# A change to a kernel

A Trainium2 kernel in raw Bass. Each change is traced through the code before it is run; then its result is given, and at the end why.

## The inputs

From the reference program:

~~~python
D_MODEL = 1024
BATCH = 1
SEQ = 256
DEPTH = 2
DEC_BATCH = 1
DEC_SEQ = 64
PAST_LEN = 128
CHUNK = 64
WINDOW = 128
HEAD_DIM = 64
SWA_HEADS = 8
SWA_KV_HEADS = 2
FOX_HEADS = 8
D_FF = 2816
CONV_W = 3
ROPE_THETA = 10000.0
Q_BLOCK = 128
LN_EPS = 1e-5
NEG = -1e30
ALPHA = (2.0 * DEPTH) ** 0.25
BETA = (8.0 * DEPTH) ** -0.25
SWA_Q = SWA_HEADS * HEAD_DIM
SWA_KV = SWA_KV_HEADS * HEAD_DIM
FOX_W = FOX_HEADS * HEAD_DIM
SIZES = [SWA_Q, SWA_KV, SWA_KV, FOX_W, FOX_W, FOX_W, FOX_HEADS, D_MODEL, D_MODEL]
SPLIT_AT = [int(v) for v in np.cumsum(SIZES)[:-1]]
D_IN = int(sum(SIZES))
V_COLS = [(SWA_Q + SWA_KV, SWA_Q + 2 * SWA_KV), (SWA_Q + 2 * SWA_KV + 2 * FOX_W, SWA_Q + 2 * SWA_KV + 3 * FOX_W)]
SCALE = HEAD_DIM ** -0.5
kernel_name = 'hybrid_swa_sink_fox_convffn_stream_step'
_drawn_inputs = setup_inputs
def setup_inputs(seed: int = 0) -> dict:
    key = jax.random.key(seed)
    ks = jax.random.split(key, 32)
    f32 = jnp.float32
    nrm = lambda k, shape, s: jax.random.normal(k, shape, f32) * s
    swa_rows = min(WINDOW, PAST_LEN)
    col_scale = jnp.ones((D_IN,), f32)
    for lo, hi in V_COLS:
        col_scale = col_scale.at[lo:hi].set(BETA)
    return {
        'x_prompt': nrm(ks[0], (BATCH, SEQ, D_MODEL), 1.0),
        'x_sample': nrm(ks[1], (DEC_BATCH, DEC_SEQ, D_MODEL), 1.0),
        'cache_swa_k': nrm(ks[2], (DEPTH, DEC_BATCH, swa_rows, SWA_KV_HEADS, HEAD_DIM), 1.0),
        'cache_swa_v': nrm(ks[3], (DEPTH, DEC_BATCH, swa_rows, SWA_KV_HEADS, HEAD_DIM), 1.0),
        'cache_fox_k': nrm(ks[4], (DEPTH, DEC_BATCH, PAST_LEN, FOX_HEADS, HEAD_DIM), 1.0),
        'cache_fox_v': nrm(ks[5], (DEPTH, DEC_BATCH, PAST_LEN, FOX_HEADS, HEAD_DIM), 1.0),
        'cache_fox_logf': jax.nn.log_sigmoid(1.0 + nrm(ks[6], (DEPTH, DEC_BATCH, PAST_LEN, FOX_HEADS), 1.0)),
        'state_conv': nrm(ks[7], (DEPTH, DEC_BATCH, CONV_W - 1, D_FF), 1.0),
        'w_in': nrm(ks[8], (DEPTH, D_MODEL, D_IN), D_MODEL ** -0.5) * col_scale,
        'b_f': 1.0 + nrm(ks[9], (DEPTH, FOX_HEADS), 0.1),
        'attn_sink': nrm(ks[10], (DEPTH, SWA_HEADS), 0.1),
        'w_pa': nrm(ks[11], (DEPTH, SWA_Q, D_MODEL), SWA_Q ** -0.5),
        'w_pb': nrm(ks[12], (DEPTH, FOX_W, D_MODEL), FOX_W ** -0.5),
        'w_o': nrm(ks[13], (DEPTH, D_MODEL, D_MODEL), D_MODEL ** -0.5) * BETA,
        'ln1_g': 1.0 + nrm(ks[14], (DEPTH, D_MODEL), 0.02),
        'ln1_b': nrm(ks[15], (DEPTH, D_MODEL), 0.02),
        'w_gate': nrm(ks[16], (DEPTH, D_MODEL, D_FF), D_MODEL ** -0.5),
        'w_up': nrm(ks[17], (DEPTH, D_MODEL, D_FF), D_MODEL ** -0.5) * BETA,
        'conv_w': nrm(ks[18], (DEPTH, CONV_W, D_FF), CONV_W ** -0.5),
        'conv_b': nrm(ks[19], (DEPTH, D_FF), 0.01),
        'w_down': nrm(ks[20], (DEPTH, D_FF, D_MODEL), D_FF ** -0.5) * BETA,
        'ln2_g': 1.0 + nrm(ks[21], (DEPTH, D_MODEL), 0.02),
        'ln2_b': nrm(ks[22], (DEPTH, D_MODEL), 0.02),
    }
def setup_inputs(seed=0):
    import zlib
    import numpy as np
    out = dict(_drawn_inputs(seed))
    spreads = {}
    factors = {'cache_fox_k': 4.098,
     'cache_fox_v': 2.743,
     'cache_fox_logf': 8.0,
     'state_conv': 3.173,
     'attn_sink': 64.0,
     'conv_b': 35.562}
    for name, (base, spread) in spreads.items():
        noise = np.random.default_rng([zlib.crc32(name.encode()), seed]).standard_normal(out[name].shape)
        drawn = base * np.exp(spread * noise) if base else spread * noise
        out[name] = __import__('jax').numpy.asarray(drawn.astype(out[name].dtype))
    for name, factor in factors.items():
        out[name] = (out[name] * factor).astype(out[name].dtype)
    return out
~~~

## The kernel

This version passes the check below. Parts that the changes do not touch are left out, as marked.

~~~python
from contextlib import ExitStack
import numpy as np
import concourse.bass as bass
from concourse import mybir
P = 128
F32, F32R, BF16 = mybir.dt.float32, mybir.dt.float32r, mybir.dt.bfloat16
ALU = mybir.AluOpType
ACT = mybir.ActivationFunctionType
AX = mybir.AxisListType
DM, TP, TS, DEPTH, PAST = 1024, 256, 64, 2, 128
HD, DFF, CONV = 64, 2816, 3
CHUNK = 64
# ... lines 13 to 17 left out
TOK = TP + TS
KC = DM // P
FT = DFF // P
KEYS = TOK + PAST
KV = 10
NH = 8
PAIRS = 8
C_QA, C_KA, C_VA, C_QB, C_KB, C_VB, C_F, C_GA, C_GB = 0, 512, 640, 768, 1280, 1792, 2304, 2312, 3336
P_STATE, P_CW, P_CB = 0, 2 * FT, 5 * FT
# ... lines 27 to 29 left out
ROWS_A = 5 * FT
ROWS_B = P_ALL - ROWS_A
CF_ID, CF_ROT, CF_MEAN, CF_COS, CF_SIN = 0, 128, 256, 384, 384 + TOK
CF_ALL = CF_SIN + TOK
CB_ID, CB_FOX, CB_SWA, CB_SMP, CB_SEL, CB_SELS = 0, 128, 512, 896, 1088, 1088 + NH * P
CB_ALL = CB_SELS + 4 * P
SLOTS = 4
# ... lines 37 to 50 left out
UNITS = unit_list()
NU = len(UNITS)
AHEAD = 3
DOWN_CHUNKS = [(0, 8), (8, 15), (15, FT)]
AT = {u[:2] + ((u[2],) if u[0] == "down" else ()): n for n, u in enumerate(UNITS) if u}
# ... lines 56 to 72 left out
TILE = {t: n for n, t in enumerate(TILES)}
# ... lines 74 to 77 left out
    kind, i = tile
    return AT[("pab", i)] if kind in ("pa", "pb") else AT[("down", i, 2)] if kind == "down" else AT[tile]
SCHEDULE = {}
def at_unit(u, *step):
    SCHEDULE.setdefault(u, []).append(step)
# ... lines 83 to 95 left out
for _t in range(8):
    at_unit(9 + _t + (_t >= 4), "kv", 2 + _t)
for _p in range(PAIRS):
    _a = 8 + 3 * _p
    at_unit(_a, "scores", _p)
    at_unit(_a + 1, "soften", _p)
    at_unit(_a + 2, "turn", _p)
# ... lines 103 to 122 stand in the diff
STORES_KV = 8
def constants():
    f = np.zeros((P, CF_ALL), np.float32)
    f[:, CF_ID:CF_ID + P] = np.eye(P)
    for m in range(P):
        f[m + 32 if m % 64 < 32 else m - 32, CF_ROT + m] = -1.0 if m % 64 < 32 else 1.0
    f[:, CF_MEAN:CF_MEAN + P] = 1.0 / DM
    half = HD // 2
# ... lines 131 to 140 left out
    back = 2 * CHUNK
# ... lines 142 to 154 left out
def build(nc, A, O):
    (y_prompt, y_sample, p_swa_k, p_swa_v, p_fox_k, p_fox_v, p_logf, p_conv,
     s_swa_k, s_swa_v, s_fox_k, s_fox_v, s_logf, s_conv) = O
    with ExitStack() as ctx:
        def sb(name, shape, dt=F32):
            return ctx.enter_context(nc.sbuf_tensor(name, shape, dt))
        def sem(name):
            return ctx.enter_context(nc.semaphore(name))
# ... lines 163 to 165 left out
        xT = sb("xT", [P, KC, TOK])
        act_hi = sb("act_hi", [P, KC, TOK], F32R)
        act_lo = sb("act_lo", [P, KC, TOK], F32R)
        arena0 = (nc.sbuf_base + 31) // 32 * 32
        sb("arena", [P, 2 * FT * TOK])
        def within(name, first, shape, dt=F32):
# ... lines 172 to 180 left out
        gates = sb("gates", [P, 2 * KC, TOK])
        kcache = sb("kcache", [P, 5 * P])
        vcache = sb("vcache", [P, 5 * P])
        cf = sb("cf", [P, CF_ALL])
        cb = sb("cb", [P, CB_ALL], BF16)
        rows_a = sb("rows_a", [ROWS_A, P])
        rows_b = sb("rows_b", [ROWS_B, P])
        par = sb("par", [P, P_ALL])
        lf_cache = sb("lf_cache", [P, NH])
        b_f = sb("b_f", [NH, 1])
        sinks = sb("sinks", [P, NH])
# ... lines 192 to 205 left out
        roped_b = sb("roped_b", [P, TOK])
        probs = sb("probs", [P, 2, 960])
# ... lines 208 to 211 left out
        rden = sb("rden", [P, PAIRS, 5])
        EXT = TOK + 4
        a_ext = sb("a_ext", [P, 2, EXT])
        conv = sb("conv", [P, 2, EXT - 2])
        hf = stage
        tails = sb("tails", [P, 4 * FT])
# ... lines 218 to 225 stand in the diff
        id32, rot = cf[:, CF_ID:CF_ID + P], cf[:, CF_ROT:CF_ROT + P]
        mean_w = cf[:, CF_MEAN:CF_MEAN + P]
# ... lines 228 to 235 stand in the diff
        unit_used = sem("unit_used")
        copied = sem("copied")
        a_gated, b_gated = sem("a_gated"), sem("b_gated")
        spare_done = sem("spare_done")
        cache_turned, logf_turned = sem("cache_turned"), sem("logf_turned")
        params_ready = sem("params_ready")
        x_copied = sem("x_copied")
        x_hi_made, x_split = sem("x_hi_made"), sem("x_split")
        z_ready, log_ready, logf_ready, f_ready = sem("z_ready"), sem("log_ready"), sem("logf_ready"), sem("f_ready")
        roped = sem("roped")
        kv_turned = sem("kv_turned")
        max_ready, exp_done, sink_done, probs_ready = (sem("max_ready"), sem("exp_done"), sem("sink_done"),
                                                       sem("probs_ready"))
        turned_act, turned_dve = sem("turned_act"), sem("turned_dve")
        o_hi_made, o_split = sem("o_hi_made"), sem("o_split")
# ... lines 251 to 263 stand in the diff
        set_once = sem("set_once")
        act_chain, dve_chain = sem("act_chain"), sem("dve_chain")
        gate_pass = sem("gate_pass")
        def n(l, k, per):
            return l * per + k
        def unit_n(l, u):
            return l * NU + u
        def released(l, key):
            kind, i = key
            return {"params": (params_ready, n(l, 1, 1)), "cache": (cache_turned, n(l, i + 1, 2)),
                    "rope": (roped, n(l, i + 1, 5)), "logft": (logf_turned, n(l, 1, 1)),
                    "kv": (kv_turned, n(l, i + 1, KV)), "tails": (tails_turned, n(l, 1, 1)),
                    "s0": (exp_done, n(l, 3 * i + 1, 3 * PAIRS)), "s1": (exp_done, n(l, 3 * i + 2, 3 * PAIRS)),
# ... lines 277 to 283 stand in the diff
                return copied, n(l, COPIED[tile], N_COPIED)
            return {"pa": (a_gated, n(l, i + 1, KC)), "pb": (b_gated, n(l, i + 1, KC)),
                    "wo": (r_ready, n(l, i + 1, 2 * KC)), "down": (r_ready, n(l, KC + i + 1, 2 * KC)),
                    "up": (h_ready, n(l, i + 1, FT))}[kind]
        per_slot = [0] * SLOTS
        landed_at = []
        for u in range(NU):
# ... lines 291 to 296 stand in the diff
        def spare(l, key):
            return bank[4 + USE[key] % 4], FIRST + n(l, USE[key] + 1, N_USES)
        def width(u):
            kind, _, c = UNITS[u]
            return (DOWN_CHUNKS[c][1] - DOWN_CHUNKS[c][0] if kind == "down" else KC) * P
# ... lines 302 to 315 stand in the diff
                    slot = u % SLOTS
                    sp.wait_ge(lo_made, unit_n(l, u + 1))
                    sp.sem_inc(gate_pass, 1)
                    flat = raw[:, slot, :]
                    dst = flat.rearrange("p (c e) -> p c e", e=P)
                    if kind == "qa":
                        for g in range(2):
                            sp.dma_start(dst[:, :, g * HD:(g + 1) * HD],
                                         columns(A["w_in"], l, C_QA + (i + 4 * g) * HD, HD)).then_inc(landed[slot], 16)
                    elif kind == "pab":
# ... lines 326 to 329 left out
                        sp.dma_start(dst[:, 4:8, :], columns(A["w_pb"], l, i * P)).then_inc(landed[slot], 16)
                    elif kind == "down":
                        k0, k1 = DOWN_CHUNKS[c]
                        sp.dma_start(dst[:, 0:k1 - k0, :],
                                     columns(A["w_down"], l, i * P)[:, k0:k1, :]).then_inc(landed[slot], 16)
                    else:
                        w, c0 = {"ka": ("w_in", C_KA), "va": ("w_in", C_VA), "kb": ("w_in", C_KB),
                                 "vb": ("w_in", C_VB), "qb": ("w_in", C_QB), "ga": ("w_in", C_GA), "forget": ("w_in", C_F),
# ... lines 338 to 363 stand in the diff
                passed(logf_turned, n(l, 1, 1))
                pool.dma_start(p_logf[l, 0].rearrange("(t p) h -> p t h", p=P), logf_t[:, 0:2, :]).then_inc(logf_stored, 16)
                pool.dma_start(s_logf[l, 0], logf_t[0:TS, 2, :]).then_inc(logf_stored, 16)
                def store_kv(dst_p, dst_s, f0, nf, window_only):
                    cols = slice(f0 * P, (f0 + nf) * P)
                    if window_only:
                        pool.dma_start(dst_p[l, 0].rearrange("t h d -> t (h d)"), kv[:, 1, cols]).then_inc(kv_stored, 16)
# ... lines 371 to 382 left out
                passed(tails_turned, n(l, 1, 1))
                pool.dma_start(p_conv[l, 0].rearrange("r (j p) -> (r j) p", p=P), tails_t[0:2 * FT, :]).then_inc(conv_stored, 16)
                pool.dma_start(s_conv[l, 0].rearrange("r (j p) -> (r j) p", p=P),
                               tails_t[2 * FT:4 * FT, :]).then_inc(conv_stored, 16)
# ... lines 387 to 406 stand in the diff
                at = TILE[tile]
                if at >= 4:
                    pe.wait_ge(*tile_released(l, TILES[at - 4]))
                return bank[at % 4]
            def products(out, slot, n_chunks, hi, lo, k0, begin, end, ready=None, c0=0):
                for c in range(n_chunks):
# ... lines 413 to 417 left out
                    mm = pe.matmul(out, wl, hi[:, k0 + c, :], start=False, stop=end and c == n_chunks - 1)
                return mm
            def group(l, u0, count):
# ... lines 421 to 423 left out
                for c in range(KC):
                    pe.wait_ge(x_split, n(l, split_n + c + 1, 2 * KC))
                    for k, out in enumerate(outs):
                        mm = products(out, (u0 + k) % SLOTS, 1, act_hi, act_lo, c, c == 0, c == KC - 1, c0=c)
# ... lines 428 to 445 left out
                    out = claim_tile(l, ("down", i)) if c == 0 else bank[TILE[("down", i)] % 4]
# ... lines 447 to 451 left out
            def done(mm):
                mm.then_inc(spare_done, 1)
            def turned(out, src):
                rows, cols = src.shape
                if cols == P:
                    return pe.transpose(out, src, id32[0:rows, 0:rows])
                return pe.matmul(out, src, id32[0:rows, 0:rows], start=True, stop=True)
            def settled():
                pe.sem_inc(gate_pass, 1)
            def step(l, kind, i):
# ... lines 462 to 489 left out
                elif kind == "kv":
                    b = claim(l, ("kv", i))
                    if i == 0:
                        pe.wait_ge(roped, n(l, 1, 5))
                        src = kT[:, 0, :]
                    else:
                        pe.wait_ge(copied, n(l, COPIED[KV_TILES[i]], N_COPIED))
                        src = kT[:, i - 1, :] if 2 <= i < 6 else stage[:, value_stage(i), :]
                    for t in range(3):
                        w = P if t < 2 else TS
                        mm = turned(b[0:w, t * P:(t + 1) * P], src[:, t * P:t * P + w])
# ... lines 501 to 503 left out
                elif kind == "turn":
                    pe.wait_ge(probs_ready, n(l, i + 1, PAIRS))
                    pr = probs[:, i % 2, :]
                    for hd in range(2):
                        b = claim(l, (f"t{hd}", i))
                        for k in range(3):
                            c0 = 3 * P * hd + k * P
                            mm = turned(b[:, k * P:(k + 1) * P], pr[:, c0:c0 + P])
                        done(mm)
                    b = claim(l, ("t2", i))
                    turned(b[:, 0:P], pr[:, 6 * P + TS:6 * P + TS + PAST])
                    done(turned(b[0:TS, P:2 * P], pr[:, 6 * P:6 * P + TS]))
                elif kind == "values":
                    values(l, i)
                elif kind == "shift":
                    pe.wait_ge(r_ready, n(l, KC * i + 1, 2 * KC))
                    b = claim(l, ("shift", i))
# ... lines 521 to 540 stand in the diff
                else:
                    pe.wait_ge(roped, n(l, p + 2, 5))
                k = kT[:, p - 3, :] if fox else kT[:, 0, :]
                mask = CB_FOX if fox else CB_SWA
                for hd in range(2):
                    b = claim(l, (f"s{hd}", p))
                    rows = slice(hd * HD, (hd + 1) * HD)
# ... lines 548 to 557 left out
                for hd in range(2):
                    rows = slice(hd * HD, (hd + 1) * HD)
                    mm = pe.matmul(b[rows, 0:TS + PAST], qT[rows, p, TP:TOK], k[rows, TP:KEYS],
                                   start=True, stop=not fox)
                if fox:
                    pe.matmul(b[:, 0:TS + PAST], cb[0:72, CB_SELS + (p - 4) * P:CB_SELS + (p - 3) * P],
                              fparts[:, 3 * P:3 * P + TS + PAST], start=False, stop=False)
                    mm = pe.matmul(b[:, 0:TS + PAST], id16, cb[:, CB_SMP:CB_SMP + TS + PAST], start=False, stop=True)
                done(mm)
            def values(l, p):
# ... lines 568 to 574 left out
                for hd in range(2):
# ... lines 576 to 581 left out
                    pe.matmul(b[rows, P:TP], kv[:, 0, v], pt[:, P:2 * P], start=False, stop=False,
                              skip_group_check=True)
                    pe.matmul(b[rows, P:TP], kv[:, 1, v], pt[:, 2 * P:3 * P], start=False, stop=True,
                              skip_group_check=True)
                    pe.matmul(b[rows, TP:TOK], vcache[:, vc], probs_t[:, 2, sample], start=False, stop=False,
                              skip_group_check=True)
                    mm = pe.matmul(b[rows, TP:TOK], kv[0:TS, 2, v],
# ... lines 589 to 596 stand in the diff
                    w = P if t < 2 else TS
                    mm = turned(bank[4 + o % 4][:, t * P:t * P + w], xin[0:w, t, o * P:(o + 1) * P])
                done(mm)
            with pe.Fori(0, DEPTH) as l:
                for kind, i in SCHEDULE[TOP]:
                    step(l, kind, i)
                for u in range(NU):
                    if u in GROUPED:
                        group(l, u, GROUPED[u])
                    elif UNITS[u] and not any(u0 < u < u0 + GROUPED[u0] for u0 in GROUPED):
# ... lines 607 to 620 stand in the diff
            sc = nc.scalar
            chain = [0]
            def link(ins):
                chain[0] += 1
                ins.then_inc(act_chain, 1)
                act.wait_ge(act_chain, chain[0])
            def hi_part(l, u):
                kind, _, c = UNITS[u]
# ... lines 629 to 637 left out
            def after(l, u):
# ... lines 639 to 699 left out
            def step(l, kind, i):
# ... lines 701 to 705 left out
                elif kind == "scores":
                    pr = probs[:, i % 2, :]
                    for g, (key, c0, w) in enumerate(GROUPS):
# ... lines 709 to 714 left out
                        at = 3 * P * key + c0
# ... lines 716 to 731 left out
                elif kind == "values":
                    b, v = spare(l, ("o", i))
                    act.wait_ge(spare_done, v)
                    sc.copy(o_hi[:, i, :], b[:, 0:TOK]).then_inc(o_hi_made, 1)
                elif kind == "shift":
                    b, v = spare(l, ("shift", i))
                    act.wait_ge(spare_done, v)
                    sc.activation(shift, b[:, 0:TOK], ACT.Copy, scale=float(KC)).then_inc(shift_ready, 1)
                    sc.activation(warm[:], eps_t[:], ACT.Sqrt)
                elif kind == "norm":
                    b, v = spare(l, ("mean", i))
# ... lines 743 to 749 stand in the diff
                        for out in (xT[:, o, :], act_hi[:, o, :]):
                            ins = sc.activation(out, gates[:, KC + o, :], ACT.Identity,
                                                bias=par[:, b0 + o:b0 + o + 1], scale=par[:, g0 + o:g0 + o + 1])
                        ins.then_inc(x_hi_made, 1)
            act.wait_ge(set_once, 4)
            for o in range(KC):
                act.wait_ge(x_copied, o + 1)
                sc.copy(act_hi[:, o, :], xT[:, o, :]).then_inc(x_hi_made, 1)
# ... lines 758 to 777 left out
        def _(dve):
            ve = nc.vector
            chain = [0]
            def link(ins):
                chain[0] += 1
                ins.then_inc(dve_chain, 1)
                dve.wait_ge(dve_chain, chain[0])
            def lo_part(l, u):
                slot = u % SLOTS
                dve.wait_ge(hi_made, unit_n(l, u + credit(u)))
                w = width(u)
                hi = w_hi[:, slot, :, :].rearrange("p c e -> p (c e)")[:, 0:w]
                ve.tensor_tensor(w_lo[:, slot, :, :].rearrange("p c e -> p (c e)")[:, 0:w], raw[:, slot, 0:w],
                                 hi.bitcast(F32), ALU.subtract).then_inc(lo_made, credit(u))
# ... lines 792 to 794 left out
            def after(l, u):
                kind, i, c = UNITS[u]
                if kind == "pab":
                    b = tile_wait(l, ("pa", i))
                    dve.wait_ge(copied, n(l, COPIED[("gb", i)], N_COPIED))
                    ma, g = merged_a[:, i % 2, :], gates[:, i, :]
                    if i >= 2:
                        dve.wait_ge(m_split, n(l, i - 1, KC))
                    ve.scalar_tensor_tensor(ma, g, 1.0, b[:, 0:TOK], ALU.add, ALU.mult).then_inc(a_gated, 1)
                    b = tile_wait(l, ("pb", i))
                    gb = gates[:, KC + i, :]
# ... lines 806 to 814 stand in the diff
                    e, cv = a_ext[:, i % 2, :], conv[:, i % 2, :]
                    if i == 0:
                        history(l, 0)
                    if i + 1 < FT:
                        history(l, i + 1)
                    dve.wait_ge(conv_begun, n(l, i + 1, FT))
                    for s, last in ((0, TP), (1, TOK + 2)):
                        ve.tensor_copy(tails[:].rearrange("p (s r j) -> p s r j", s=2, r=2)[:, s, :, i],
                                       e[:, last:last + 2]).then_inc(tail_copied, 1)
                    link(ve.scalar_tensor_tensor(cv, e[:, 1:3 + TOK], par[:, P_CW + FT + i:P_CW + FT + i + 1], cv,
                                                 ALU.mult, ALU.add))
                    ve.scalar_tensor_tensor(cv, e[:, 0:2 + TOK], par[:, P_CW + i:P_CW + i + 1], cv, ALU.mult,
                                            ALU.add).then_inc(conv_done, 1)
                    if i > 0:
                        h_part(l, i - 1)
                elif kind == "up":
                    b = tile_wait(l, ("up", i))
                    dve.wait_ge(gelu_done, n(l, i + 1, FT))
                    cv, h = conv[:, i % 2, :], hf[:, i % 2, :]
                    if i >= 2:
                        dve.wait_ge(h_split, n(l, i - 1, FT))
                    ve.tensor_tensor(h[:, 0:TP], cv[:, 0:TP], b[:, 0:TP], ALU.mult)
                    ve.tensor_tensor(h[:, TP:TOK], cv[:, TP + 2:TOK + 2], b[:, TP:TOK],
# ... lines 838 to 843 stand in the diff
                    ve.scalar_tensor_tensor(gates[:, o, :], xT[:, o, :], ALPHA, b[:, 0:TOK], ALU.mult,
                                            ALU.add).then_inc(r_ready, 1)
                else:
                    ve.tensor_tensor(gates[:, o, :], gates[:, o, :], b[:, 0:TOK], ALU.add).then_inc(r_ready, 1)
                if o == FROM_SHIFTED - 1:
                    dve.wait_ge(shift_ready, n(l, norm + 1, 2))
                    dve.wait_ge(r_ready, n(l, KC * norm + o + 1, 2 * KC))
                    first = gates[:, 0:FROM_SHIFTED, :]
# ... lines 852 to 856 left out
                for k in {3: (1,), 4: (2, 3), 5: (4,), 6: (5, 6)}.get(o, ()):
# ... lines 858 to 861 left out
                    ins = ve.tensor_tensor(sum_sq, gates[:, KC, :] if k == 1 else sum_sq, gates[:, KC + k, :], ALU.add)
# ... lines 863 to 876 left out
            def step(l, kind, i):
# ... lines 878 to 914 left out
                elif kind == "logft":
                    b, v = spare(l, ("logft", 0))
                    dve.wait_ge(spare_done, v)
                    dve.wait_ge(rows_free, n(l, 1, 1))
                    ve.tensor_copy(logf_t[:, 0:2, :], b[:, 0:2 * NH].rearrange("p (t h) -> p t h", t=2))
                    ve.tensor_copy(logf_t[0:TS, 2, :], b[0:TS, 2 * NH:3 * NH]).then_inc(logf_turned, 1)
                elif kind == "rope":
                    x = stage[:, 0, :] if i == 0 else qT[:, i - 1, :]
                    out = kT[:, 0, 0:TOK] if i == 0 else qT[:, i - 1, :]
                    b, v = spare(l, ("rope", i))
# ... lines 925 to 936 stand in the diff
                    for g, (key, c0, w) in enumerate(GROUPS):
                        b, v = spare(l, (f"s{key}", i))
                        if g in (0, 2, 4):
                            dve.wait_ge(spare_done, v)
                        ins = ve.tensor_reduce(nmax[:, i, g:g + 1], b[:, c0:c0 + w], AX.X, ALU.max, negate=True)
                    if i < 4:
# ... lines 943 to 945 left out
                        ins = ve.tensor_tensor(sink_e[:, i, :], sink5[:, i, :], nmax[:, i, :], ALU.add)
# ... lines 947 to 957 left out
                elif kind == "turn":
                    if i > 0:
                        dve.wait_ge(spare_done, spare(l, ("o", i - 1))[1])
                    b, v = spare(l, ("t1", i))
                    dve.wait_ge(spare_done, v)
                    ve.tensor_copy(probs_t[:, 1, :], b[:, 0:3 * P]).then_inc(turned_dve, 1)
                elif kind == "values":
                    b, v = spare(l, ("o", i))
                    dve.wait_ge(o_hi_made, n(l, i + 1, PAIRS))
# ... lines 967 to 991 stand in the diff
                elif kind == "tails":
                    b, v = spare(l, ("tails", 0))
                    dve.wait_ge(spare_done, v)
                    dve.wait_ge(rows_free, n(l, 1, 1))
                    ve.tensor_copy(tails_t[:], b[0:4 * FT, 0:P]).then_inc(tails_turned, 1)
            dve.sem_inc(lo_made, SLOTS)
            dve.sem_inc(unit_used, SLOTS)
            dve.sem_inc(o_split, 1)
            dve.sem_inc(rows_free, 1)
            ve.memset(a_ext[:, :, 0:2], 0.0).then_inc(set_once, 1)
# ... lines 1002 to 1009 stand in the diff
            dve.wait_ge(x_copied, KC)
            dve.sem_inc(var_ready, 2)
            for o in range(KC):
                dve.wait_ge(x_hi_made, o + 1)
                ve.tensor_tensor(act_lo[:, o, :], xT[:, o, :], act_hi[:, o, :].bitcast(F32),
                                 ALU.subtract).then_inc(x_split, 1)
            for u in range(AHEAD):
                lo_part(0, u)
            with dve.Fori(0, DEPTH) as l:
                dve.wait_ge(x_split, KC * (2 * l + 1))
                dve.sem_inc(gate_pass, 1)
                dve.sem_clear(dve_chain)
                chain[0] = 0
# ... lines 1023 to 1042 stand in the diff
        (DEPTH, 1, PAST, 2, HD), (DEPTH, 1, PAST, 2, HD), (DEPTH, 1, TS, NH, HD), (DEPTH, 1, TS, NH, HD),
        (DEPTH, 1, TS, NH), (DEPTH, 1, CONV - 1, DFF)]
def kernel(**inputs):
    import concourse.bacc as bacc
    from concourse.bass_utils import run_bass_kernel_spmd
    nc = bacc.Bacc("TRN2", target_bir_lowering=False, num_devices=1)
    const_f, const_b = constants()
    arrays, A, O = {}, {}, []
    for name, value in {**inputs, "const_f": const_f, "const_b": const_b}.items():
        a = np.ascontiguousarray(value)
        arrays["in_" + name] = a
        A[name] = nc.dram_tensor("in_" + name, a.shape, mybir.dt.from_np(a.dtype), kind="ExternalInput").ap()
    for k, shape in enumerate(OUTS):
        O.append(nc.dram_tensor(f"out_{k}", shape, F32, kind="ExternalOutput").ap())
# ... lines 1057 to 1059 left out
~~~

## The check

Each version is built for the chip and then run in the instruction-level simulator with its race detector on. The run must end, and the outputs must be finite and agree with the reference within bounds. A version can fail by a data race, a semaphore race, a deadlock, NaN or inf, wrong values, a read of memory that it has not written, or a refusal by the build. The simulator fills memory that was never written with NaN and refuses most reads of bytes that still belong to an earlier tile.

## Change 1, to the kernel above

~~~diff
--- before.py
+++ after.py
@@ -103,20 +103,23 @@
     at_unit(_a + 4, "values", _p)
 at_unit(AT[("wo", 1)], "shift", 0)
 at_unit(AT[("down", 1, 2)], "shift", 1)
-at_unit(AT[("wo", KC - 1)], "norm", 0)
-at_unit(AT[("down", 7, 2)], "norm", 1)
+NORM_UNITS = [AT[("wo", KC - 1)], AT[("down", KC - 1, 2)]]
+at_unit(NORM_UNITS[0], "norm", 0)
+at_unit(NORM_UNITS[1], "norm", 1)
 at_unit(AT[("down", 0, 1)], "tails", 0)
 USES = []
 for _u in range(TOP, NU):
     for _s, _i in SCHEDULE.get(_u, []):
+        if (_s, _i) == ("norm", 1):
+            while len(USES) % 4 != 1:
+                USES.append(None)
         USES += [(k, _i) for k in {"logf": (), "soften": (), "scores": ("s0", "s1", "s2"), "turn": ("t0", "t1", "t2"),
-                                   "values": ("o",), "norm": ("mean", "var")}.get(_s, (_s,))]
+                                   "values": ("o",), "norm": ("stats", "mean", "rstd")}.get(_s, (_s,))]
 N_USES = len(USES)
+NORM_TILES = [(0, 0, P), (P, P, TOK - 2 * P), (TOK - P, TOK - P, P)]
 FROM_SHIFTED = 3
 FIRST = KC
-LAST = 6
-while len(USES) % 4:
-    USES.append(None)
+assert len(USES) % 4 == 0
 USE = {u: n for n, u in enumerate(USES) if u}
 KV_TILES = [("ka", 0), ("va", 0)] + [("kb", t) for t in range(4)] + [("vb", t) for t in range(4)]
 LANDED_INPUTS = 14
@@ -218,8 +221,10 @@
         tails_t = sb("tails_t", [4 * FT, P])
         merged_a = probs_t[:].rearrange("p a b -> p (a b)")[:, 0:2 * TOK].rearrange("p (a b) -> p a b", a=2)
         vectors = probs[:].rearrange("p a b -> p (a b)").rearrange("p (k t) -> p k t", t=TOK)
-        shift, sum_q, sum_sq, mean_q, mean_sq, spread = [vectors[:, k, :] for k in range(6)]
-        rstd = roped_b
+        shift, sum_q, sum_sq, mean_q = [vectors[:, k, :] for k in range(4)]
+        diagonal = probs[:].rearrange("p a b -> p (a b)")[:, 4 * TOK:4 * TOK + TOK]
+        moments, mean_sq, spread, rstd = (sb("moments", [P, 6]), sb("mean_sq", [P, 3]), sb("spread", [P, 3]),
+                                          sb("rstd", [P, 3]))
         eps_t, warm = sb("eps_t", [P, 1]), sb("warm", [P, 1])
         xin = gates[:].rearrange("p a b -> p (a b)")[:, 0:3 * DM].rearrange("p (t d) -> p t d", t=3)
         bank = [ctx.enter_context(nc.psum_tensor(f"bank{i}", [P, 512], F32)) for i in range(8)]
@@ -228,8 +233,10 @@
         cos, sin = cf[:, CF_COS:CF_COS + TOK], cf[:, CF_SIN:CF_SIN + TOK]
         id16 = cb[:, CB_ID:CB_ID + P]
         cb_wide = kv[:].rearrange("p a b -> p (a b)")[:, 0:CB_ALL]
-        masks_in = sem("masks_in")
-        constants_in = sem("constants_in")
+        masks_in, masks_ready = sem("masks_in"), sem("masks_ready")
+        tables_in = sem("tables_in")
+        matrices_in = sem("matrices_in")
+        x_in = [sem("x_in0"), sem("x_in1")]
         landed = [sem(f"landed{i}") for i in range(SLOTS)]
         inputs_in = sem("inputs_in")
         hi_made, lo_made = sem("hi_made"), sem("lo_made")
@@ -251,13 +258,14 @@
         m_ready, m_hi_made, m_split = sem("m_ready"), sem("m_hi_made"), sem("m_split")
         r_ready, shift_ready, shifted, squared = sem("r_ready"), sem("shift_ready"), sem("shifted"), sem("squared")
         summed, mean_copied, var_ready = sem("summed"), sem("mean_copied"), sem("var_ready")
+        diagonal_ready = sem("diagonal_ready")
         centred = sem("centred")
         spread_ready, scaled = sem("spread_ready"), sem("scaled")
         history_set, gate_copied, conv_begun, conv_done = (sem("history_set"), sem("gate_copied"), sem("conv_begun"),
                                                            sem("conv_done"))
         gelu_done, h_ready, h_hi_made, h_split = sem("gelu_done"), sem("h_ready"), sem("h_hi_made"), sem("h_split")
         tail_copied, tails_turned = sem("tail_copied"), sem("tails_turned")
-        y_copied = sem("y_copied")
+        y_copied, y_stored = sem("y_copied"), sem("y_stored")
         rows_free = sem("rows_free")
         kv_stored, logf_stored, conv_stored, stored = (sem("kv_stored"), sem("logf_stored"), sem("conv_stored"),
                                                        sem("stored"))
@@ -277,7 +285,8 @@
                     "s2": (exp_done, n(l, 3 * i + 3, 3 * PAIRS)), "t0": (turned_act, n(l, 2 * i + 1, 2 * PAIRS)),
                     "t1": (turned_dve, n(l, i + 1, PAIRS)), "t2": (turned_act, n(l, 2 * i + 2, 2 * PAIRS)),
                     "o": (o_split, n(l, i + 1, PAIRS) + 1), "shift": (shift_ready, n(l, i + 1, 2)),
-                    "mean": (mean_copied, n(l, i + 1, 2)), "var": (var_ready, n(l, i + 1, 2) + 2)}[kind]
+                    "mean": (mean_copied, n(l, i + 1, 2)), "stats": (var_ready, n(l, i + 1, 2) + 2),
+                    "rstd": (scaled, n(l, KC * i + KC, 2 * KC))}[kind]
         def tile_released(l, tile):
             kind, i = tile
             if kind in BY_SCALAR:
@@ -291,6 +300,7 @@
             if UNITS[u]:
                 per_slot[u % SLOTS] += 16 * unit_dmas(u)
             landed_at.append(per_slot[u % SLOTS])
+        Y_BANKS = bank[4:7] + bank[0:3]
         block = ctx.enter_context(nc.Block())
         def value_stage(i):
             return 1 if i == 1 else i % 2
@@ -302,14 +312,34 @@
         GROUPS = [(0, 0, P), (0, P, TP), (1, 0, P), (1, P, TP), (2, 0, TS + PAST)]
         @block.sync
         def _(sp):
-            sp.dma_start(xin[:, 0:2, :], A["x_prompt"][0].rearrange("(t p) d -> p t d", p=P)).then_inc(constants_in, 16)
-            sp.dma_start(xin[0:TS, 2, :], A["x_sample"][0]).then_inc(constants_in, 16)
-            sp.dma_start(cf[:], A["const_f"]).then_inc(constants_in, 16)
-            sp.dma_start(cb_wide, A["const_b"]).then_inc(masks_in, 16)
+            sp.dma_start(cf[:, 0:CF_COS], A["const_f"][:, 0:CF_COS]).then_inc(matrices_in, 16)
+            for half in range(2):
+                cols = slice(half * DM // 2, (half + 1) * DM // 2)
+                sp.dma_start(xin[:, 0:2, cols],
+                             A["x_prompt"][0].rearrange("(t p) d -> p t d", p=P)[:, :, cols]).then_inc(x_in[half], 16)
+                sp.dma_start(xin[0:TS, 2, cols], A["x_sample"][0][:, cols]).then_inc(x_in[half], 16)
             def columns(w, l, c0, width=P):
                 return w[l].rearrange("(c p) e -> p c e", p=P)[:, :, c0:c0 + width]
+            def small_inputs(l):
+                def load(dst, src):
+                    sp.dma_start(dst, src).then_inc(inputs_in, 16)
+                sp.wait_ge(o_split, n(l, 1, PAIRS))
+                sp.sem_inc(gate_pass, 1)
+                load(rows_a[0:2 * FT, :], A["state_conv"][l, 0].rearrange("r (j p) -> (r j) p", p=P))
+                load(rows_a[2 * FT:5 * FT, :], A["conv_w"][l].rearrange("r (j p) -> (r j) p", p=P))
+                load(rows_b[0:FT, :], A["conv_b"][l].rearrange("(j p) -> j p", p=P))
+                for k, name in enumerate(("ln1_g", "ln1_b", "ln2_g", "ln2_b")):
+                    load(rows_b[FT + k * KC:FT + (k + 1) * KC, :], A[name][l].rearrange("(j p) -> j p", p=P))
+                load(lf_cache[:], A["cache_fox_logf"][l, 0])
+                load(b_f[:], A["b_f"][l].rearrange("(h a) -> h a", a=1))
+                load(sinks[:], A["attn_sink"][l].rearrange("(a h) -> a h", a=1).to_broadcast([P, NH]))
+                for tile, s, f in ((kcache, "cache_swa_k", "cache_fox_k"), (vcache, "cache_swa_v", "cache_fox_v")):
+                    load(tile[:, 0:P], A[s][l, 0].rearrange("t h d -> t (h d)"))
+                    load(tile[:, P:5 * P], A[f][l, 0].rearrange("t h d -> t (h d)"))
             with sp.Fori(0, DEPTH) as l:
                 for u in range(NU):
+                    if u == AHEAD:
+                        small_inputs(l)
                     if UNITS[u] is None:
                         continue
                     kind, i, c = UNITS[u]
@@ -338,26 +368,25 @@
                                  "gb": ("w_in", C_GB), "wo": ("w_o", 0), "gate": ("w_gate", 0),
                                  "up": ("w_up", 0)}[kind]
                         sp.dma_start(dst, columns(A[w], l, c0 + i * P)).then_inc(landed[slot], 16)
+            for half in range(2):
+                cols = slice(half * DM // 2, (half + 1) * DM // 2)
+                sp.wait_ge(y_copied, 3 * half + 2)
+                sp.dma_start(y_prompt[0].rearrange("(t p) d -> p t d", p=P)[:, :, cols],
+                             xin[:, 0:2, cols]).then_inc(y_stored, 16)
+                sp.wait_ge(y_copied, 3 * half + 3)
+                sp.dma_start(y_sample[0][:, cols], xin[0:TS, 2, cols]).then_inc(y_stored, 16)
+            sp.wait_ge(y_stored, 64)
         @block.gpsimd
         def _(pool):
             def passed(wait_sem, value):
                 pool.wait_ge(wait_sem, value)
                 pool.sem_inc(gate_pass, 1)
+            pool.wait_ge(x_in[1], 32)
+            pool.dma_start(cf[:, CF_COS:CF_ALL], A["const_f"][:, CF_COS:CF_ALL]).then_inc(tables_in, 16)
+            pool.dma_start(cb_wide, A["const_b"]).then_inc(masks_in, 16)
+            pool.wait_ge(masks_in, 16)
+            nc.gpsimd.tensor_copy(cb[:], cb_wide).then_inc(masks_ready, 1)
             with pool.Fori(0, DEPTH) as l:
-                def load(dst, src):
-                    pool.dma_start(dst, src).then_inc(inputs_in, 16)
-                passed(o_split, n(l, 1, PAIRS))
-                load(rows_a[0:2 * FT, :], A["state_conv"][l, 0].rearrange("r (j p) -> (r j) p", p=P))
-                load(rows_a[2 * FT:5 * FT, :], A["conv_w"][l].rearrange("r (j p) -> (r j) p", p=P))
-                load(rows_b[0:FT, :], A["conv_b"][l].rearrange("(j p) -> j p", p=P))
-                for k, name in enumerate(("ln1_g", "ln1_b", "ln2_g", "ln2_b")):
-                    load(rows_b[FT + k * KC:FT + (k + 1) * KC, :], A[name][l].rearrange("(j p) -> j p", p=P))
-                load(lf_cache[:], A["cache_fox_logf"][l, 0])
-                load(b_f[:], A["b_f"][l].rearrange("(h a) -> h a", a=1))
-                load(sinks[:], A["attn_sink"][l].rearrange("(a h) -> a h", a=1).to_broadcast([P, NH]))
-                for tile, s, f in ((kcache, "cache_swa_k", "cache_fox_k"), (vcache, "cache_swa_v", "cache_fox_v")):
-                    load(tile[:, 0:P], A[s][l, 0].rearrange("t h d -> t (h d)"))
-                    load(tile[:, P:5 * P], A[f][l, 0].rearrange("t h d -> t (h d)"))
                 keep = PAST - TS
                 pool.dma_start(s_swa_k[l, 0, 0:keep], A["cache_swa_k"][l, 0, TS:PAST]).then_inc(stored, 16)
                 pool.dma_start(s_swa_v[l, 0, 0:keep], A["cache_swa_v"][l, 0, TS:PAST]).then_inc(stored, 16)
@@ -387,20 +416,20 @@
                 passed(logf_stored, 32 * n(l, 1, 1))
                 passed(conv_stored, 32 * n(l, 1, 1))
                 pool.sem_inc(rows_free, 1)
-            pool.wait_ge(y_copied, LAST)
-            pool.dma_start(y_prompt[0].rearrange("(t p) d -> p t d", p=P), xin[:, 0:2, :]).then_inc(stored, 16)
-            pool.dma_start(y_sample[0], xin[0:TS, 2, :]).then_inc(stored, 16)
             pool.wait_ge(kv_stored, 16 * STORES_KV * DEPTH)
             pool.wait_ge(logf_stored, 32 * DEPTH)
             pool.wait_ge(conv_stored, 32 * DEPTH)
-            pool.wait_ge(stored, 16 * (2 * DEPTH + 2))
+            pool.wait_ge(stored, 32 * DEPTH)
         @block.tensor
         def _(pe):
             def claim(l, key):
                 at = USE[key]
-                if at >= 4:
-                    pe.wait_ge(*released(l, USES[at - 4]))
-                else:
+                back = at - 4
+                while back >= 0 and USES[back] is None:
+                    back -= 4
+                if back >= 0:
+                    pe.wait_ge(*released(l, USES[back]))
+                elif at < 3:
                     pe.wait_ge(var_ready, n(l, 2, 2))
                 return bank[4 + at % 4]
             def claim_tile(l, tile):
@@ -521,20 +550,34 @@
                     done(pe.matmul(b[:, 0:TOK], mean_w, gates[:, 0, :], start=True, stop=True))
                 elif kind == "norm":
                     pe.wait_ge(summed, n(l, i + 1, 2))
+                    stats = claim(l, ("stats", i))
                     mean = claim(l, ("mean", i))[:, 0:TOK]
-                    square = claim(l, ("var", i))[:, 0:TOK]
+                    def by_token(src, c0, first=False):
+                        for k, (t0, _, _) in enumerate(NORM_TILES):
+                            mm = pe.matmul(stats[:, c0 + k:c0 + k + 1], src[:, t0:t0 + P], mean_w[:, 0:1],
+                                           start=first and k == 0, stop=False, skip_group_check=True)
+                        return mm
+                    by_token(sum_q, 0, first=True)
+                    by_token(sum_sq, 3)
                     pe.matmul(mean, mean_w, sum_q, start=True, stop=False)
-                    pe.matmul(square, mean_w, sum_sq, start=True, stop=False)
+                    q, sq = gates[:, KC - 1, :], gates[:, 2 * KC - 1, :]
                     pe.wait_ge(r_ready, n(l, KC * i + KC, 2 * KC))
-                    done(pe.matmul(mean, mean_w, gates[:, KC - 1, :], start=False, stop=True))
+                    by_token(q, 0)
                     pe.wait_ge(squared, n(l, KC * i + KC, 2 * KC))
-                    done(pe.matmul(square, mean_w, gates[:, 2 * KC - 1, :], start=False, stop=True))
+                    done(by_token(sq, 3))
+                    done(pe.matmul(mean, mean_w, q, start=False, stop=True))
+                    b = claim(l, ("rstd", i))
+                    for k, (_, c0, w) in enumerate(NORM_TILES):
+                        pe.wait_ge(diagonal_ready, n(l, 3 * i + k + 1, 6))
+                        mm = pe.matmul(b[:, c0:c0 + w], mean_w, diagonal[:, c0:c0 + w], start=True, stop=True)
+                    done(mm)
                 elif kind == "tails":
                     pe.wait_ge(tail_copied, n(l, 2 * FT, 2 * FT))
                     b = claim(l, ("tails", 0))
                     done(turned(b[0:4 * FT, 0:P], tails[:]))
             def scores(l, p):
                 fox = p >= 4
+                pe.wait_ge(masks_ready, 1)
                 if fox:
                     pe.wait_ge(f_ready, n(l, 1, 1))
                     pe.wait_ge(copied, n(l, COPIED[("qb", p - 4)], N_COPIED))
@@ -589,8 +632,10 @@
                                    probs_t[0:TS, 2, P + hd * TS:P + (hd + 1) * TS], start=False, stop=True,
                                    skip_group_check=True)
                 done(mm)
-            pe.wait_ge(constants_in, 48)
+            pe.wait_ge(matrices_in, 16)
             for o in range(KC):
+                if o % (KC // 2) == 0:
+                    pe.wait_ge(x_in[2 * o // KC], 32)
                 if o >= 4:
                     pe.wait_ge(x_copied, o - 3)
                 for t in range(3):
@@ -607,14 +652,13 @@
                         unit(l, u)
                     for kind, i in SCHEDULE.get(u, []):
                         step(l, kind, i)
-            pe.wait_ge(x_split, DEPTH * 2 * KC + KC)
             for k in range(6):
-                t, half = k // 2, k % 2
+                half, t = k // 3, k % 3
                 w = P if t < 2 else TS
-                if k >= 4:
-                    pe.wait_ge(y_copied, k - 3)
                 for c in range(4):
-                    mm = turned(bank[4 + k % 4][0:w, c * P:(c + 1) * P], xT[:, 4 * half + c, t * P:t * P + w])
+                    o = 4 * half + c
+                    pe.wait_ge(x_split, DEPTH * 2 * KC + o + 1)
+                    mm = turned(Y_BANKS[k][0:w, c * P:(c + 1) * P], xT[:, o, t * P:t * P + w])
                 done(mm)
         @block.scalar
         def _(act):
@@ -743,7 +787,7 @@
                     act.wait_ge(spare_done, v)
                     sc.copy(mean_q, b[:, 0:TOK]).then_inc(mean_copied, 1)
                     act.wait_ge(var_ready, n(l, i + 1, 2) + 2)
-                    sc.activation(spread, spread, ACT.Sqrt, bias=eps_t[:]).then_inc(spread_ready, 1)
+                    sc.activation(spread[:], spread[:], ACT.Sqrt, bias=eps_t[:]).then_inc(spread_ready, 1)
                     g0, b0 = (P_LN1G, P_LN1B) if i == 0 else (P_LN2G, P_LN2B)
                     for o in range(KC):
                         act.wait_ge(scaled, n(l, KC * i + o + 1, 2 * KC))
@@ -806,9 +850,10 @@
                     ve.scalar_tensor_tensor(gb, gb, 1.0, b[:, 0:TOK], ALU.add, ALU.mult).then_inc(b_gated, 1)
                     dve.wait_ge(b_gated, n(l, i + 1, KC))
                     ve.tensor_tensor(ma, ma, gb, ALU.add).then_inc(m_ready, 1)
-                    dve.wait_ge(m_hi_made, n(l, i + 1, KC))
-                    ve.scalar_tensor_tensor(act_lo[:, i, :], ma, 0.5, act_hi[:, i, :].bitcast(F32), ALU.mult,
-                                            ALU.subtract).then_inc(m_split, 1)
+                    if i > 0:
+                        merged_lo(l, i - 1)
+                    if i == KC - 1:
+                        merged_lo(l, i)
                 elif kind == "wo" or (kind == "down" and c == 2):
                     norm_tile(l, kind, 0 if kind == "wo" else 1, i)
                 elif kind == "gate":
@@ -838,6 +883,10 @@
                                      ALU.mult).then_inc(h_ready, 1)
                 elif kind == "down" and i == 0 and c == 0:
                     h_part(l, FT - 1)
+            def merged_lo(l, i):
+                dve.wait_ge(m_hi_made, n(l, i + 1, KC))
+                ve.scalar_tensor_tensor(act_lo[:, i, :], merged_a[:, i % 2, :], 0.5, act_hi[:, i, :].bitcast(F32),
+                                        ALU.mult, ALU.subtract).then_inc(m_split, 1)
             def norm_tile(l, kind, norm, o):
                 b = tile_wait(l, (kind, o))
                 if o < FROM_SHIFTED:
@@ -925,12 +974,15 @@
                     dve.wait_ge(spare_done, v)
                     if i > 0:
                         dve.wait_ge(roped, n(l, i, 5))
+                    dve.wait_ge(tables_in, 16)
                     ve.tensor_tensor(roped_b[:], sin, b[:, 0:TOK], ALU.mult)
                     link(ve.tensor_tensor(roped_a[:], x, cos, ALU.mult))
                     ve.tensor_tensor(out, roped_a[:], roped_b[:], ALU.add).then_inc(roped, 1)
                 elif kind == "kv":
                     b, v = spare(l, ("kv", i))
                     dve.wait_ge(spare_done, v)
+                    if i == 0:
+                        dve.wait_ge(masks_ready, 1)
                     ve.tensor_copy(kv[:, 0:2, i * P:(i + 1) * P], b[:, 0:2 * P].rearrange("p (t c) -> p t c", t=2))
                     ve.tensor_copy(kv[0:TS, 2, i * P:(i + 1) * P], b[0:TS, 2 * P:3 * P]).then_inc(kv_turned, 1)
                 elif kind == "scores":
@@ -967,25 +1019,32 @@
                     ve.tensor_tensor(o_lo[:, i, :], b[:, 0:TOK], o_hi[:, i, :].bitcast(F32),
                                      ALU.subtract).then_inc(o_split, 1)
                 elif kind == "norm":
-                    dve.wait_ge(mean_copied, n(l, i + 1, 2))
-                    link(ve.tensor_tensor(mean_sq, mean_q, mean_q, ALU.mult))
-                    b, v = spare(l, ("var", i))
+                    b, v = spare(l, ("stats", i))
                     dve.wait_ge(spare_done, v)
-                    ve.tensor_tensor(spread, b[:, 0:TOK], mean_sq, ALU.subtract).then_inc(var_ready, 1)
+                    link(ve.tensor_copy(moments[:], b[:, 0:6]))
+                    link(ve.tensor_tensor(mean_sq[:], moments[:, 0:3], moments[:, 0:3], ALU.mult))
+                    ve.tensor_tensor(spread[:], moments[:, 3:6], mean_sq[:], ALU.subtract).then_inc(var_ready, 1)
                     def centre(o):
                         ve.tensor_tensor(gates[:, o, :], gates[:, o, :], mean_q, ALU.subtract).then_inc(centred, 1)
+                    dve.wait_ge(spread_ready, n(l, i + 1, 2))
+                    link(ve.reciprocal(rstd[:], spread[:]))
+                    for k, (_, c0, w) in enumerate(NORM_TILES):
+                        ve.tensor_scalar(diagonal[:, c0:c0 + w], id32[:, 0:w], rstd[:, k:k + 1], float(DM), ALU.mult,
+                                         ALU.mult).then_inc(diagonal_ready, 1)
+                    dve.wait_ge(mean_copied, n(l, i + 1, 2))
                     centre(0)
-                    dve.wait_ge(spread_ready, n(l, i + 1, 2))
-                    link(ve.reciprocal(rstd[:], spread))
+                    centre(1)
+                    b, v = spare(l, ("rstd", i))
+                    dve.wait_ge(spare_done, v)
                     def lo(o):
                         dve.wait_ge(x_hi_made, KC + n(l, KC * i + o + 1, 2 * KC))
                         ve.tensor_tensor(act_lo[:, o, :], xT[:, o, :], act_hi[:, o, :].bitcast(F32),
                                          ALU.subtract).then_inc(x_split, 1)
                     for o in range(KC):
                         dve.wait_ge(centred, n(l, KC * i + o + 1, 2 * KC))
-                        ve.tensor_tensor(gates[:, KC + o, :], gates[:, o, :], rstd[:], ALU.mult).then_inc(scaled, 1)
-                        if o + 1 < KC:
-                            centre(o + 1)
+                        ve.tensor_tensor(gates[:, KC + o, :], gates[:, o, :], b[:, 0:TOK], ALU.mult).then_inc(scaled, 1)
+                        if o + 2 < KC:
+                            centre(o + 2)
                         if o > 0:
                             lo(o - 1)
                     lo(KC - 1)
@@ -1002,8 +1061,6 @@
             ve.memset(ones8[:], 1.0).then_inc(set_once, 1)
             ve.memset(fparts[:], 0.0).then_inc(set_once, 1)
             ve.memset(eps_t[:], EPS).then_inc(set_once, 1)
-            dve.wait_ge(masks_in, 16)
-            ve.tensor_copy(cb[:], cb_wide).then_inc(set_once, 1)
             for o in range(KC):
                 dve.wait_ge(spare_done, o + 1)
                 ve.tensor_copy(xT[:, o, :], bank[4 + o % 4][:, 0:TOK]).then_inc(x_copied, 1)
@@ -1023,20 +1080,24 @@
                 for kind, i in SCHEDULE[TOP]:
                     step(l, kind, i)
                 for u in range(NU):
+                    if u == NORM_UNITS[1]:
+                        after(l, u)
                     if u + AHEAD >= NU:
                         with dve.If(l < DEPTH - 1):
                             lo_part(l + 1, u + AHEAD - NU)
-                    elif UNITS[u + AHEAD]:
+                    elif UNITS[u + AHEAD] and u not in NORM_UNITS:
                         lo_part(l, u + AHEAD)
-                    if UNITS[u]:
+                    if UNITS[u] and u != NORM_UNITS[1]:
                         after(l, u)
+                    if u == NORM_UNITS[0]:
+                        lo_part(l, u + AHEAD)
                     for kind, i in SCHEDULE.get(u, []):
                         step(l, kind, i)
             for k in range(6):
-                t, half = k // 2, k % 2
+                half, t = k // 3, k % 3
                 w = P if t < 2 else TS
                 dve.wait_ge(spare_done, FIRST + DEPTH * N_USES + k + 1)
-                ve.tensor_copy(xin[0:w, t, half * 512:(half + 1) * 512], bank[4 + k % 4][0:w, :]).then_inc(y_copied, 1)
+                ve.tensor_copy(xin[0:w, t, half * DM // 2:(half + 1) * DM // 2], Y_BANKS[k][0:w, :]).then_inc(y_copied, 1)
 OUTS = [(1, TP, DM), (1, TS, DM),
         (DEPTH, 1, 128, 2, HD), (DEPTH, 1, 128, 2, HD), (DEPTH, 1, TP, NH, HD), (DEPTH, 1, TP, NH, HD),
         (DEPTH, 1, TP, NH), (DEPTH, 1, CONV - 1, DFF),
~~~

### Trace

1. The diff, in order.
 - Schedule: `NORM_UNITS` is named, norm takes three spare uses (`stats`, `mean`, `rstd`), padding precedes norm 1, and `NORM_TILES` is added.
 - Buffers: `diagonal` in `probs`; small `moments`, `mean_sq`, `spread`, `rstd`.
 - Semaphores: `masks_ready`, `tables_in`, `matrices_in`, `x_in`, `diagonal_ready`, `y_stored`.
 - `released` and `Y_BANKS`: banks 4,5,6,0,1,2.
 - Sync: split input loads, `small_inputs` moved from gpsimd, y stores.
 - Gpsimd: tables, masks, the `cb` copy.
 - Tensor: `claim`, norm, masks wait, x waits, y turns.
 - Scalar: `spread[:]`.
 - Vector: `merged_lo` one unit late, table and mask waits, norm, `set_once`, `lo_part` order, y copies.

2. Spare uses. The kinds in `released` give params 1, cache 2, rope 5, logft 1, kv 10, scores 24, turn 24, values 8, shift 2, tails 1, norm 6: 84. Norm 1 is at the last down unit, so 81 uses precede it; 81 % 4 = 1, so no `None` is inserted, and 84 % 4 = 0 satisfies the assert. A `None` inside would have broken the `spare_done` count, since `N_USES` counts it; there is none. `stats`, `mean`, `rstd` are 81, 82, 83, on banks 5, 6, 7. The tensor engine calls `done` in that same order.

3. Claims. The tail of the list is o7=74, shift0=75, stats0=76, mean0=77, rstd0=78, tails=79, shift1=80. Use 80 waits on stats0 (`var_ready`), 81 on mean0, 82 on rstd0 (`scaled` at 16l+8), 83 on tails. Each wait names the reader of the bank.

4. Layer 1, uses 0 to 2 wait only `var_ready >= 4`. Does this cover bank 6, which `sc.copy(mean_q, ...)` reads? `var_ready` no longer follows `mean_copied`. The tensor engine, however, passed `diagonal_ready` in norm 1; that follows `spread_ready`, whose Sqrt is behind the mean copy on ScalarE, a strict FIFO by the Trainium skill's PSUM page. The pattern of one increment on the last of two instructions also carries `logf_turned`. Bank 6 is free. Bank 5 was read by the linked `moments` copy before `var_ready`, and bank 4 by shift 1 before that.

5. Use 3 (bank 7) waits on nothing in `claim`. In layer 1, are the vector reads of `rstd` finished? The multiplies end before `lo(KC - 1)`, the 24th `x_split`. `group` waits `x_split` at `n(l, split_n + c + 1, 2 * KC)`, which for l=1, c=7 and a first `split_n` of 0 is 24. If the top steps are params and the two caches, exactly three uses, use 3 lies behind that group. The lines that set `TOP` steps are left out; every other kind with a spare use but the two needs a projected tile, so the printed kinds support three. In layer 0 the earlier claims have passed `var_ready >= 2`, which follows `x_copied` 8.

6. Statistics. `src[:, t0:t0 + P]` as stationary and `mean_w[:, 0:1]` as moving give [128,1]: one mean per token. Starts 0, 128, 192 all stay within 320. The first matmul has `start=True` and clears the bits of the bank over all four quadrants; columns 1 to 5 overwrite on their first write, and chunk 7 adds. No second `start` enters the bank before the read, so nothing is lost. No matmul sets `stop`; the skill's PSUM page states that `last_mm` has no observable effect, and `skip_group_check=True` is given. The simulator's view of an unclosed group is a small residue of doubt.

7. Variance to broadcast. `moments` [P,6] is copied and linked, `mean_sq` linked, `spread` = E[q²] − mean². Sqrt with `eps_t` follows `var_ready`; `reciprocal` follows `spread_ready` and is linked before its use as a pointer scalar, as the same-engine hazard requires. The diagonal is id × rstd × 1024, and `mean_w` is 1/1024, so `matmul(b, mean_w, diagonal)` puts rstd of token n in every row. Tile 1 uses `id32[:, 0:64]`, tokens 128 to 191; tile 2 covers 192 to 319. All 320 columns are written. The values are right.

8. Does `diagonal` overlap a live vector? It takes columns 1280 to 1599 of 1920; `mean_q` ends at 1280. Old `probs` readers on the tensor engine precede the stats completion that the vector engine waits for. The next layer's exp writes follow score matmuls issued after the diagonal matmuls.

9. Does `centre` overwrite `gates[:, 7]` while mean still reads it? `centre(0)` follows `mean_copied`, thus follows the mean matmul. `gates[:, 15]`, read by `by_token(sq, 3)`, is rewritten after `spare_done` for stats. `centre` runs two ahead: centre(0), centre(1), then o+2 up to 7; eight `centred` increments, each waited as o+1. No cycle: mean is done before the tensor engine waits for `diagonal_ready`, and the three waits are 6l+3i+k+1.

10. Small inputs: 2+1+4+3+4 = 14 loads, equal to `LANDED_INPUTS`. In layer 1 they can now start before gpsimd finishes its stores. `o_split >= 9` means all eight values steps of layer 0 are finished, so `kcache`, `vcache`, `sinks`, `rows_a` and the rest have been read; the printed stores read `kv`, `logf_t`, `tails_t`. Units 0 to 2 ahead of them need only lo parts of the previous layer, so sync does not block.

11. Constants. `cf[:, 0:384]` holds id, rot and mean; the tensor engine waits `matrices_in`. cos and sin wait for `tables_in` 16. `cb` is written by gpsimd in SBUF, legal; scores wait `masks_ready`. `cb_wide` lies over `kv` (2624 of 3840 columns); the first kv write waits `masks_ready` when i is 0. `set_once` has four increments left, and the printed scalar wait is 4. x halves: `2 * o // KC` is 0 for o<4 and 1 after, each at 32.

12. Vector order. `merged_lo(i-1)` runs at pab i; writing `ma` at i≥2 waits `m_split` i−1, supplied at pab i−1. The last unit emits both 6 and 7, so `m_split` reaches 8. `lo_part` moved after `after` at wo 7 and down 7 is for units three ahead; the tile awaited needs only its own earlier lo part. Nothing circular appears.

13. Output. The tensor engine waits `x_split` 33 to 40; six distinct banks need no reuse wait. Bank 7, still being read, is not among them; the tile banks were read before `r_ready`. The vector copies into `xin` (over `gates` 8 and 9) come after `lo(7)`, hence after all of the scalar engine's reads. `y_copied` reaches 2, 3, 5, 6 as waited; four stores give 64. Gpsimd's `stored` is two per layer, 32·DEPTH.

14. Space and semaphores: a few dozen bytes per partition and six more semaphores; a total of the space cannot be formed.

15. No failure follows from the printed lines. The riskiest new access is use 3 overwriting bank 7 in layer 1; the group's `x_split` wait closes it if the top steps use three banks. The unclosed stats group ranks next. The forecast is a pass.

Verdict before the run: it passes the check (chance of passing: 82 in 100).

### Result

The version passed the check.

## Why change 1 passed

A near version failed with a semaphore race:

~~~text
SemaphoreRace: PE (I-1229) waits for semaphore $103 constants_in >= 48, which can be met by SP (I-59) (incremented it to 16), SP (I-60) (incremented it to 32), SP (I-61) (incremented it to 48) and also by SP (I-61) (incremented it to 48), SP (I-62) (incremented it to 64), SP (I-63) (incremented it to 80): on hardware the wait may pass after either.
~~~

From that version to this one (the hunks that bear on the fault; 4 others are left out):

~~~diff
--- before.py
+++ after.py
@@ -237,5 +236,6 @@
         masks_in, masks_ready = sem("masks_in"), sem("masks_ready")
         tables_in = sem("tables_in")
-        constants_in = sem("constants_in")
+        matrices_in = sem("matrices_in")
+        x_in = [sem("x_in0"), sem("x_in1")]
         landed = [sem(f"landed{i}") for i in range(SLOTS)]
         inputs_in = sem("inputs_in")
@@ -312,10 +313,10 @@
         @block.sync
         def _(sp):
-            sp.dma_start(cf[:, 0:CF_COS], A["const_f"][:, 0:CF_COS]).then_inc(constants_in, 16)
+            sp.dma_start(cf[:, 0:CF_COS], A["const_f"][:, 0:CF_COS]).then_inc(matrices_in, 16)
             for half in range(2):
                 cols = slice(half * DM // 2, (half + 1) * DM // 2)
                 sp.dma_start(xin[:, 0:2, cols],
-                             A["x_prompt"][0].rearrange("(t p) d -> p t d", p=P)[:, :, cols]).then_inc(constants_in, 16)
-                sp.dma_start(xin[0:TS, 2, cols], A["x_sample"][0][:, cols]).then_inc(constants_in, 16)
+                             A["x_prompt"][0].rearrange("(t p) d -> p t d", p=P)[:, :, cols]).then_inc(x_in[half], 16)
+                sp.dma_start(xin[0:TS, 2, cols], A["x_sample"][0][:, cols]).then_inc(x_in[half], 16)
             def columns(w, l, c0, width=P):
                 return w[l].rearrange("(c p) e -> p c e", p=P)[:, :, c0:c0 + width]
@@ -381,5 +382,5 @@
                 pool.wait_ge(wait_sem, value)
                 pool.sem_inc(gate_pass, 1)
-            pool.wait_ge(constants_in, 80)
+            pool.wait_ge(x_in[1], 32)
             pool.dma_start(cf[:, CF_COS:CF_ALL], A["const_f"][:, CF_COS:CF_ALL]).then_inc(tables_in, 16)
             pool.dma_start(cb_wide, A["const_b"]).then_inc(masks_in, 16)
@@ -632,7 +633,8 @@
                                    skip_group_check=True)
                 done(mm)
+            pe.wait_ge(matrices_in, 16)
             for o in range(KC):
                 if o % (KC // 2) == 0:
-                    pe.wait_ge(constants_in, 48 if o == 0 else 80)
+                    pe.wait_ge(x_in[2 * o // KC], 32)
                 if o >= 4:
                     pe.wait_ge(x_copied, o - 3)
~~~

The start-up loads were the easiest place to break. `xin` and the matrix columns of `cf` arrive by five DMAs, and the tensor engine is meant to start before all five are in.

In the near version all five raised `constants_in`, ending at 80, while PE waited for 48. The message names I-59, I-60 and I-61 as one way to 48, and lists I-61, I-62 and I-63 as increments that can also meet it. A count of 48 therefore did not say which three loads had landed. The rule is in the message. The Trainium skill's DMA page gives the mechanism: a DMA's engines finish independently, so DMAs in flight on one semaphore can fill each other's count.

Here each wait on a semaphore of the changed start-up loads equals everything that semaphore can hold. `matrices_in` gets one DMA and is waited at 16. Each `x_in[half]` gets two and is waited at 32, by `pe.wait_ge(x_in[2 * o // KC], 32)` and by `pool.wait_ge(x_in[1], 32)`. `tables_in` and `masks_in` have one DMA each and are waited at 16. No wait for part of a semaphore's DMAs is left in the changed start-up path.

The final stores keep the rule too: four DMAs on `y_stored`, waited at 64.

On a chip. No chip run of this version is shown, and a pass in the simulator leaves that open.

The trace in hindsight. The forecast was right. Step 11 covered the deciding place, but only as "each at 32"; it never said that 32 is the semaphore's whole total, which is what rules out the near version's race.

Step 13 is false in "`xin` (over `gates` 8 and 9)": 3 × 1024 = 3072 columns at 320 each cover `gates` 0 to 9; 8 and 9 are only the part of them that ScalarE reads in the norm.

Step 5 rested on left-out lines, the `TOP` steps and `split_n`. The pass fits its account of bank 7 without proving it. The doubt in step 6 about a stats group that never sets `stop=True` is settled for the simulator; the space and semaphore totals of step 14 are settled for the build.

To carry over. When start-up loads are split so that a consumer can begin early, check that every wait equals the full total of its semaphore, or that each increment it does not count is ordered after the wait or after the increments it counts; a wait for part of several in-flight DMAs on one semaphore does not say which have landed.
